# A change to a kernel

A Trainium2 kernel in raw Bass. Each change is traced through the code before it is run; then its result is given, and at the end why.

## The inputs

From the reference program:

~~~python
D_MODEL = 1024
BATCH = 1
SEQ = 256
DEPTH = 1
N_META = 16
BLOCK = 128
PREFIX = BLOCK
N_PAD = PREFIX - N_META
ATT_HEADS = 16
ATT_KV_HEADS = 2
ATT_GROUP = ATT_HEADS // ATT_KV_HEADS
ATT_HEAD_DIM = 64
WINDOW = 128
RET_HEADS = 4
RET_KEY_DIM = 128
RET_VALUE_DIM = 256
ATT_Q_W = ATT_HEADS * ATT_HEAD_DIM
ATT_KV_W = ATT_KV_HEADS * ATT_HEAD_DIM
RET_QK_W = RET_HEADS * RET_KEY_DIM
RET_V_W = RET_HEADS * RET_VALUE_DIM
GATE_W = 2 * D_MODEL
SPLIT_POINTS = (ATT_Q_W,
                ATT_Q_W + ATT_KV_W,
                ATT_Q_W + 2 * ATT_KV_W,
                ATT_Q_W + 2 * ATT_KV_W + RET_QK_W,
                ATT_Q_W + 2 * ATT_KV_W + 2 * RET_QK_W,
                ATT_Q_W + 2 * ATT_KV_W + 2 * RET_QK_W + RET_V_W,
                ATT_Q_W + 2 * ATT_KV_W + 2 * RET_QK_W + 2 * RET_V_W)
IN_WIDTH = ATT_Q_W + 2 * ATT_KV_W + 2 * RET_QK_W + 2 * RET_V_W + GATE_W
N_EXPERTS = 32
TOP_K = 4
D_FF = 1024
SWIGLU_ALPHA = 1.702
SWIGLU_LIMIT = 7.0
EPS = 1e-5
def setup_inputs(seed: int = 0) -> dict:
    key = jax.random.key(seed)
    ks = jax.random.split(key, 20)
    f32 = jnp.float32
    nrm = lambda k, s, sc: jax.random.normal(k, s, f32) * sc
    return {
        "x": nrm(ks[0], (BATCH, SEQ, D_MODEL), 1.0),
        "meta_tokens": nrm(ks[1], (N_META, D_MODEL), 1.0),
        "mix_norm_gain": 1.0 + nrm(ks[2], (DEPTH, D_MODEL), 0.02),
        "w_in": nrm(ks[3], (DEPTH, D_MODEL, IN_WIDTH), D_MODEL ** -0.5),
        "q_norm_gain": 1.0 + nrm(ks[4], (DEPTH, ATT_HEAD_DIM), 0.02),
        "k_norm_gain": 1.0 + nrm(ks[5], (DEPTH, ATT_HEAD_DIM), 0.02),
        "attn_sinks": nrm(ks[6], (DEPTH, ATT_HEADS), 0.5),
        "w_attn_branch": nrm(ks[7], (DEPTH, ATT_Q_W, D_MODEL), ATT_Q_W ** -0.5),
        "w_ret_branch": nrm(ks[8], (DEPTH, RET_V_W, D_MODEL), RET_V_W ** -0.5),
        "w_out": nrm(ks[9], (DEPTH, D_MODEL, D_MODEL), D_MODEL ** -0.5),
        "ffn_norm_gain": 1.0 + nrm(ks[10], (DEPTH, D_MODEL), 0.02),
        "w_router": nrm(ks[11], (DEPTH, D_MODEL, N_EXPERTS), D_MODEL ** -0.5),
        "b_router": nrm(ks[12], (DEPTH, N_EXPERTS), 0.01),
        "w_gate_up": nrm(ks[13], (DEPTH, N_EXPERTS, D_MODEL, 2 * D_FF), D_MODEL ** -0.5),
        "b_gate_up": nrm(ks[14], (DEPTH, N_EXPERTS, 2 * D_FF), 0.01),
        "w_down": nrm(ks[15], (DEPTH, N_EXPERTS, D_FF, D_MODEL), D_FF ** -0.5),
        "b_down": nrm(ks[16], (DEPTH, N_EXPERTS, D_MODEL), 0.01),
    }
def setup_inputs(seed=0):
    import zlib
    import numpy as np
    out = dict(_drawn_inputs(seed))
    spreads = {}
    factors = {'q_norm_gain': 6.981,
     'k_norm_gain': 4.021,
     'b_router': 3.115,
     'b_gate_up': 8.0,
     'b_down': 8.0}
    for name, (base, spread) in spreads.items():
        noise = np.random.default_rng([zlib.crc32(name.encode()), seed]).standard_normal(out[name].shape)
        drawn = base * np.exp(spread * noise) if base else spread * noise
        out[name] = __import__('jax').numpy.asarray(drawn.astype(out[name].dtype))
    for name, factor in factors.items():
        out[name] = (out[name] * factor).astype(out[name].dtype)
    return out
~~~

## The kernel

This version passes the check below. Parts that the changes do not touch are left out, as marked.

~~~python
from contextlib import ExitStack
import numpy as np
import concourse.bass as bass
from concourse import mybir
F32 = mybir.dt.float32
I32 = mybir.dt.int32
U32 = mybir.dt.uint32
ALU = mybir.AluOpType
ACT = mybir.ActivationFunctionType
AX = mybir.AxisListType
P = 128
D = 1024
KC = D // P
META, TOK = 16, 256
ALL = META + TOK
BLK = 128
HEADS, DH = 16, 64
PAIRS = HEADS // 2
RH, RDK, RDV = 4, 128, 256
EXPERTS, TOPK, FF = 32, 4, 1024
# ... lines 21 to 25 left out
CAP = 64
# ... lines 27 to 42 left out
CHUNKS = chunk_table()
AT = {c: i for i, c in enumerate(CHUNKS)}
CONST_COLS = {}
def _const_layout():
    at = 0
# ... lines 48 to 54 left out
PARAM_COLS = {}
def _param_layout():
    at = 0
# ... lines 58 to 63 left out
def constants():
    t = np.zeros((P, N_CONST), np.float64)
    def put(name, a):
        at, n = CONST_COLS[name]
# ... lines 68 to 93 left out
def build(nc, xT, mix_w, consts, params, b_down, w_gate_up, w_down, out):
    with ExitStack() as ctx:
        def sem(name):
            return ctx.enter_context(nc.semaphore(name))
# ... lines 98 to 101 left out
        def region(cols):
            at = cursor[0]
# ... lines 104 to 106 left out
        def cut(reg, at, shape, parts=P):
            n = int(np.prod(shape))
            v = reg[0:parts, at:at + n]
            if len(shape) == 2:
                return v.rearrange("p (a b) -> p a b", b=shape[1])
            if len(shape) == 3:
                return v.rearrange("p (a b c) -> p a b c", b=shape[1], c=shape[2])
            return v
        x_sb = cut(region(KC * ALL), 0, (KC, ALL))
        r_q = region(KC * TOK)
        qT, sig_rg, merged = (cut(r_q, 0, (KC, TOK)) for _ in range(3))
        u2tok = cut(r_q, 0, (2, D))
        at_att = cursor[0]
        r_att = region(KC * ALL)
        xsq, attT = cut(r_att, 0, (KC, ALL)), cut(r_att, 0, (PAIRS, TOK))
        e_gate, e_up = (cut(r_att, 1024 * i, (8, 2 * CAP)) for i in range(2))
        r_rg = region(KC * TOK)
        end_rg = cursor[0]
        rgT = cut(r_rg, 0, (KC, TOK))
        e_sig, e_act = (cut(r_rg, 1024 * i, (8, 2 * CAP)) for i in range(2))
        r_gate = region(4 * TOK)
        gate_sb, e_out = cut(r_gate, 0, (4, TOK)), cut(r_gate, 0, (D,))
        xeT_1 = cut(r_gate, 0, (KC, 2 * CAP))
        r_rq = region(RH * TOK + RH * ALL)
        rqT, rkT = cut(r_rq, 0, (RH, TOK)), cut(r_rq, RH * TOK, (RH, ALL))
        xeT = cut(r_rq, 0, (KC, 2 * CAP))
        rt = 1024
        logits, chosen, wgt, posm = (cut(r_rq, rt + 64 * i, (2, EXPERTS)) for i in range(4))
        top8 = cut(r_rq, rt + 256, (2, 8))
        top8i = cut(r_rq, rt + 272, (2, 8)).bitcast(U32)
        top8f = cut(r_rq, rt + 288, (2, 8))
        neg_top, wsum, wrec = (cut(r_rq, rt + 304 + 2 * i, (2,)) for i in range(3))
        n_max, n_over, n_tmp = (cut(r_rq, rt + 310 + i, (1,)) for i in range(3))
        over_i = cut(r_rq, rt + 314, (1,)).bitcast(I32)
        root_tok, r_tok = (cut(r_rq, rt + 348 + 2 * i, (2,)) for i in range(2))
        wgtT = cut(r_rq, rt + 352, (TOK,))
        r_rv = region(3 * D)
        k_two = cut(r_rv, 0, (ALL,))
# ... lines 145 to 152 stand in the diff
        prob = cut(r_p, 0, (2, 2, SCW))
        probT_meta = cut(r_p, 4 * SCW, (TOK,))
        probT = cut(r_p, 4 * SCW + 4 * BLK, (6, BLK))
        sel, selw, selwT = cut(r_p, 0, (2, 2 * CAP)), cut(r_p, 256, (2, 2 * CAP)), cut(r_p, 512, (TOK,))
        rs, rs_meta = cut(r_p, 0, (RH, 3 * BLK)), cut(r_p, RH * 3 * BLK, (RH, TOK))
        r_tmp = region(4 * 2 * TOK)
# ... lines 159 to 164 stand in the diff
        con = region(N_CONST)
        r_u = region(KC * ALL)
        u_sb, u2T = cut(r_u, 0, (KC, ALL)), cut(r_u, 0, (KC, TOK))
        small = region(96)
        q_norm, q_rho, q_slope = (cut(small, 32 * i, (2, PAIRS, 2)) for i in range(3))
        v_tok = region(2)
        hit = root[:, 0:2 * TOPK * EXPERTS].rearrange("p (t r e) -> p t r e", t=2, r=TOPK)
        soft = region(40)
        s_max, s_neg, s_sink, s_esink, s_sum, s_den, s_rec = (cut(soft, 4 * i, (2, 2)) for i in range(7))
        def const(name, parts=P):
            at, n = CONST_COLS[name]
            return con[0:parts, at:at + n]
# ... lines 177 to 179 left out
        def param(name):
            at, n = PARAM_COLS[name]
            return par[:, at:at + n]
        ones, ident = const("ones"), const("ident")
        decay = const("decay").rearrange("p (h q) -> p h q", h=RH)
        decay_meta = const("decay_meta", META).rearrange("p (h q) -> p h q", h=RH)
        sinks = param("sinks").rearrange("p (j x) -> p j x", x=2)
        w_rt = param("w_router").rearrange("p (k e) -> p k e", k=KC)
        b_gu = param("b_gate_up").rearrange("p (e c) -> p e c", e=EXPERTS)
        b_gu_quarter = param("b_gate_up").rearrange("p (e c a) -> p a (e c)", e=EXPERTS, a=4)
# ... lines 190 to 198 stand in the diff
        spare_landed = [sem(f"spare_landed{i}") for i in range(SPARES)]
        pair_landed = [sem(f"pair_landed{i}") for i in range(DOUBLES)]
        tail_landed = [sem(f"tail_landed{i}") for i in range(2)]
        x_in = [sem("x_in0"), sem("x_in1")]
# ... lines 203 to 220 left out
        ret_done, ret_sq, ret_stat, ret_root, ret_ready = (sem("ret_done"), sem("ret_sq"), sem("ret_stat"),
                                                          sem("ret_root"), sem("ret_ready"))
        ret_halved, meta_scored, meta_read = sem("ret_halved"), sem("meta_scored"), sem("meta_read")
        gate_sig = sem("gate_sig")
# ... lines 225 to 230 stand in the diff
        wgt_ready, wgt_turned, wgtT_ready = sem("wgt_ready"), sem("wgt_turned"), sem("wgtT_ready")
        sel_ready, selw_placed, selw_ready = sem("sel_ready"), sem("selw_placed"), sem("selw_ready")
        gu_used, dn_used, first_half = sem("gu_used"), sem("dn_used"), sem("first_half")
        bias_turned, bias_ready, added = sem("bias_turned"), sem("bias_ready"), sem("added")
        gathered, xe_ready = sem("gathered"), sem("xe_ready")
        half_gathered, half_ready = sem("half_gathered"), sem("half_ready")
# ... lines 237 to 247 left out
        def split_place(x, lo, hi):
            at = 2048 * x + lo
            return r_rv[:, at:at + hi - lo] if at < 3072 else r_gate[:, at - 3072:at - 3072 + hi - lo]
        def first_place(j):
            if j == 7:
                return spare[1], spare_landed[1], 16
            dst, arrived = homes[j]
            return dst, arrived, 16
# ... lines 256 to 281 left out
        def _(sp):
            for h in range(2):
                sp.dma_start(x_sb[:, 4 * h:4 * h + 4], xT[:, 4 * h:4 * h + 4]).then_inc(x_in[h], 16)
            for u in range(NU):
                if u >= SLOTS:
                    sp.wait_ge(proj_done, 2 * (u - SLOTS + 1))
                sp.dma_start(ring[:, u % SLOTS], mix_w[u]).then_inc(landed[u % SLOTS], 16)
# ... lines 289 to 294 left out
            def both_experts_source(lap, j):
                i, jj = divmod(j, 2)
                return w_gate_up[2 * lap:2 * lap + 2].rearrange("o (i p j) n -> p i j o n", i=4, j=2)[:, i, jj]
            def down_both_source(lap, g, i):
                return w_down[2 * lap:2 * lap + 2].rearrange("o (g p i j) n -> p g i o (j n)", g=2, i=2, j=2)[:, g, i]
            def slot_free(m, q):
                if q >= 8:
                    sp.wait_ge(gu_used, 8 * m + q + 1)
                elif q < 4:
                    sp.wait_ge(gu_used, 8 * m + q + 5)
# ... lines 305 to 315 stand in the diff
                    sp.dma_start(dst.rearrange("p (o n) -> p o n", o=2), both_experts_source(0, j)).then_inc(arrived, 16)
            def second_units():
                for q in range(12):
# ... lines 319 to 328 stand in the diff
                    else:
                        slot_free(0, q)
                    dst, arrived, _ = place(0, q)
                    if q < 4:
                        sp.dma_start(dst.rearrange("p (o n) -> p o n", o=2), both_experts_source(1, q)).then_inc(arrived, 16)
                    else:
                        src = gate_up_source(1, q) if q < 8 else down_source(0, q - 8)
                        sp.dma_start(dst, src).then_inc(arrived, 16)
            def pair_units(m, odd, lap, lap_before):
                for q in range(12):
                    dst, arrived, _ = place(m, q, odd)
                    slot_free(m, q)
                    src = gate_up_source(lap, q) if q < 8 else down_source(lap_before, q - 8)
                    sp.dma_start(dst, src).then_inc(arrived, 16)
            def last_gate_up_units(m):
                for q in range(8):
                    dst, arrived, _ = place(m, q, 0)
                    slot_free(m, q)
                    sp.dma_start(dst, gate_up_source(15, q)).then_inc(arrived, 16)
            def last_down_units(m, odd, lap, first_q, pieces):
                for n in range(4):
                    dst, arrived, _ = place(m, first_q + n, odd)
                    slot_free(m, first_q + n)
                    src = down_both_source(lap, n // 2, n % 2)
                    dst = dst.rearrange("p (o n) -> p o n", o=2)
                    if n == 3 and pieces == 2:
                        for jj in range(2):
                            part = slice(jj * D, (jj + 1) * D)
                            sp.dma_start(dst[:, :, part], src[:, :, part]).then_inc(tail_landed[jj], 16)
                    else:
                        sp.dma_start(dst, src).then_inc(arrived, 16)
# ... lines 360 to 362 left out
            sp.wait_ge(pairs_ready, 1)
            over = sp.value_load(over_i[0:1, :], min_val=0, max_val=48)
            last_m = sp.compute_val(over + 14)
            with sp.Fori(2, last_m, 2) as m:
                lap_0 = sp.compute_val(m & 15)
                lap_1 = sp.compute_val((m + 1) & 15)
                lap_2 = sp.compute_val((m + 2) & 15)
# ... lines 370 to 374 left out
            for b in range(4):
                sp.wait_ge(added, 4 * last_m + 5 + b)
                sp.dma_start(out[:, 2 * b:2 * b + 2], x_sb[:, 2 * b:2 * b + 2, META:ALL]).then_inc(stored, 16)
            sp.wait_ge(stored, 64)
# ... lines 379 to 385 stand in the diff
                    pe.wait_ge(landed[unit % SLOTS], 16 * (unit // SLOTS + 1))
                if c >= 2:
                    pe.wait_ge(proj_read, c - 1)
                if kind == "wa" and i == 0:
                    pe.wait_ge(att_read, PAIRS)
                if kind == "wr" and i == 0:
                    pe.wait_ge(ret_ready, RH)
                if kind == "out" and i == 0:
# ... lines 394 to 399 stand in the diff
                        rhs = rgT[:, k]
                    elif kind == "out":
                        rhs = merged[:, k]
                    elif kind in ("k", "v", "rk", "rv"):
                        rhs = u_sb[:, k]
                    else:
                        rhs = u_sb[:, k, META:ALL]
                    last = mm(ps[:, PROJ + half, 0:rhs.shape[-1]], w[:, k, half * P:(half + 1) * P], rhs,
                              start=(k == 0), stop=(k == KC - 1))
                last.then_inc(proj_done, 1)
            def mix_stats():
                for k in range(KC):
                    if k % 4 == 0:
                        pe.wait_ge(squared, k // 4 + 1)
                    last = mm(ps[:, SCORE, 0:ALL], one_in[:, 0:P], xsq[:, k], start=(k == 0), stop=(k == KC - 1))
                last.then_inc(mix_stat, 1)
            def mix_roots_by_token():
                pe.wait_ge(mix_root, 1)
                pe.wait_ge(early_in, 16)
                for b in range(2):
                    last = mm(ps[:, PV, 32 + b:33 + b], root[0:1, META + b * BLK:META + (b + 1) * BLK],
                              ones[0:1, 0:1], start=True, stop=True)
                last.then_inc(mix_stat, 1)
            def q_stats(j):
# ... lines 424 to 426 left out
                for b in range(2):
                    at = b * HEADS + 2 * j
# ... lines 429 to 457 left out
            def attend(j):
# ... lines 459 to 466 left out
                for x, f in enumerate(heads):
                    mm(ps[f, PV, 0:TOK], v_kv[:, 0, f], probT[:, 3 * x:3 * x + 2], start=False, stop=False,
                       skip_group_check=True)
                for x, f in enumerate(heads):
                    last = mm(ps[f, PV, BLK:TOK], v_kv[:, 1, f], probT[:, 3 * x + 2], start=False, stop=True,
                              skip_group_check=True)
                last.then_inc(att_done, 1)
            def turn_value(i):
                bank = PT_META + i % 2
                pe.wait_ge(proj_read, AT[("rv", i)] + 1)
# ... lines 477 to 481 left out
                turn(ps[:, bank, 2 * P:3 * P], t[:, META + BLK:ALL], ident).then_inc(rv_turned, 1)
# ... lines 483 to 491 left out
            def ret_scores_meta():
                pe.wait_ge(att_read, PAIRS)
                for h in range(RH):
                    bank = (SCORE + 1, PV)[h // 2]
# ... lines 496 to 509 left out
            def retain(h):
                bank = ret_bank(h)
                for v in range(2):
# ... lines 513 to 515 left out
                    last = mm(o[:, BLK:TOK], rv_tok[:, 1, f], rs[:, h, TOK:TOK + BLK], start=False, stop=True,
                              skip_group_check=True)
                last.then_inc(ret_done, 1)
            def ret_stats(h):
                pe.wait_ge(ret_halved, h + 1)
                bank = PT_META + h % 2
                if h >= 2:
                    pe.wait_ge(ret_root, h - 1)
                mm(ps[:, bank, 0:TOK], ones, sq[:, h % 2, 0:TOK], start=True, stop=True).then_inc(ret_stat, 1)
# ... lines 525 to 534 left out
            mm(ps[:, PT + 1, 0:ALL], const("heads2"), sq[:, 0, 0:ALL], start=True, stop=True).then_inc(k_stat, 1)
            pe.wait_ge(proj_read, AT[("v", 0)] + 1)
# ... lines 537 to 539 left out
            turn(ps[:, PT, P:2 * P], tmp[:, 1, META + BLK:ALL], ident).then_inc(v_turned, 1)
# ... lines 541 to 543 left out
            for i in range(PAIRS + 1):
# ... lines 545 to 550 left out
                project(c + 1)
                if i > 0:
                    attend(i - 1)
            project(AT[("ga", 2)])
            project(AT[("ga", 3)])
            for h in range(RH):
                project(AT[("rv", 2 * h)])
# ... lines 558 to 562 left out
                project(AT[("rv", 2 * h + 1)])
                turn_value(2 * h)
            project(AT[("wa", 0)])
            turn_value(2 * RH - 1)
            project(AT[("wa", 1)])
# ... lines 568 to 570 left out
            project(AT[("wa", 2)])
            ret_stats(0)
            retain(2)
            project(AT[("wa", 3)])
            ret_stats(1)
            retain(3)
            project(AT[("ga", 4)])
            ret_stats(2)
            project(AT[("ga", 5)])
# ... lines 580 to 628 stand in the diff
                              start=(t == 0), stop=(t == 1))
                return last
            def gather(bank):
                for k in range(KC):
                    last = gather_rows(bank, k)
                last.then_inc(gathered, 1)
            halves = (slice(0, CAP), slice(CAP, 2 * CAP))
# ... lines 636 to 639 left out
            def gate_up_both(j, home, columns, bank=GATE):
                if home is None:
                    pe.wait_ge(split_landed, 48)
                else:
                    w = landed_unit(home)
                for b in range(4):
                    for x, half in enumerate(halves):
                        at = x * 2048 + b * 512
                        last = mm(ps[half, bank + b], columns[:, j, half], split_place(x, b * 512, b * 512 + 512) if home is None else w[:, at:at + 512], start=(j == 0), stop=(j == 7))
                last.then_inc(gu_used, 1)
            def gate_up(i, where, columns, bank=GATE):
                w = [landed_unit(where(2 * i + x)) for x in range(2)]
                for jj in range(2):
                    j = 2 * i + jj
                    for b in range(4):
                        at = jj * 2048 + b * 512
                        for x, half in enumerate(halves):
                            last = mm(ps[half, bank + b], columns[:, j, half], w[x][:, at:at + 512],
# ... lines 658 to 685 left out
            def add_back_by_halves(m):
                for b in range(4):
                    pe.wait_ge(eout_ready, 2 * m + 1 + b // 2)
                    pe.wait_ge(added, 4 * m - 1 + b)
                    for c in range(2):
                        at = (2 * b + c) * P
                        last = mm(add_ps[:, b % 2, c], e_out[:, at:at + P], selwT, start=True, stop=True)
                    last.then_inc(summed, 1)
            def down_both(w, g, i, rows=(0, 1)):
                for b in range(2):
                    for jj in rows:
                        for x in range(2):
                            k = 4 * g + 2 * i + jj
                            at = 2048 * x + 1024 * jj + 512 * b
                            last = mm(ps[halves[x], DOWN + b], e_act[:, k, halves[x]], w[:, at:at + 512],
# ... lines 701 to 705 left out
            def add_back(m, with_bias=False):
                if with_bias:
                    pe.wait_ge(bdown_in, 16)
                for b in range(4):
                    if not (isinstance(m, int) and 4 * m + b < 2):
                        pe.wait_ge(added, 4 * m + b - 1)
                    for c in range(2):
                        at = (2 * b + c) * P
                        if with_bias:
# ... lines 715 to 724 stand in the diff
                for t in range(2):
                    last = turn(ps[0:EXPERTS, WT, t * P:(t + 1) * P], wgt[:, t], ident)
                last.then_inc(wgt_turned, 1)
                pe.wait_ge(sel_ready, 2)
                for c in range(4):
                    last = gather_rows(DOWN, c)
# ... lines 731 to 738 stand in the diff
                for c in range(4, KC):
                    last = gather_rows(GATE - 1, c)
                last.then_inc(gathered, 1)
                for j in (2, 3):
                    gate_up_both(j, place(0, j), xeT_1, DOWN)
                pe.wait_ge(xe_ready, 2)
                turn_hidden(0)
                for i in (2, 3):
                    gate_up(i, lambda q: place(0, q), xeT_1, DOWN)
            def pair(m, odd=None, last_pair=False):
                if not (isinstance(m, int) and m == 0):
                    pe.wait_ge(xe_ready, m + 2)
                    pe.wait_ge(up_biased, m + 1)
                    for i in range(4):
                        gate_up(i, lambda q: place(m, q, odd), xeT)
# ... lines 754 to 775 left out
                    pe.wait_ge(gate_read, m + 2)
                    gather(GATE)
                pe.wait_ge(selwT_ready, m + 1)
                pe.wait_ge(eout_ready, 2 * m + 2)
# ... lines 780 to 794 stand in the diff
            pair(1)
            with pe.Fori(2, last_m, 2) as m:
                pair(m, 0)
                pair(m + 1, 1)
# ... lines 799 to 812 left out
        def _(act):
            A = nc.scalar.activation
            act.dma_start(par[:, 0:KC], params[:, 0:KC]).then_inc(gain_in, 16)
            act.wait_ge(x_in[0], 16)
            A(xsq[:, 0:4], x_sb[:, 0:4], ACT.Square).then_inc(squared, 1)
            act.dma_start(con[:, 0:N_CONST_EARLY], consts[:, 0:N_CONST_EARLY]).then_inc(early_in, 16)
            act.wait_ge(x_in[1], 16)
            A(xsq[:, 4:8], x_sb[:, 4:8], ACT.Square).then_inc(squared, 1)
            act.dma_start(par[:, KC:N_PARAM], params[:, KC:N_PARAM]).then_inc(params_in, 16)
            act.wait_ge(early_in, 16)
            act.wait_ge(mix_stat, 1)
            A(root, ps[:, SCORE, 0:ALL], ACT.Sqrt, bias=const("eps"), scale=1.0 / D).then_inc(mix_root, 1)
            act.wait_ge(params_in, 16)
            act.wait_ge(proj_read, 1)
            A(sq[:, 0, 0:ALL], tmp[:, 0, 0:ALL], ACT.Square).then_inc(k_sq, 1)
            def query(j):
# ... lines 829 to 834 left out
                A(sq[:, j % 2, 0:TOK], ps[:, PROJ + c % 2, 0:TOK], ACT.Square).then_inc(q_sq, 1)
                act.wait_ge(proj_read, c)
                A(qT[:, j], ps[:, PROJ + c % 2, 0:TOK], ACT.Copy, scale=param("q_gain")).then_inc(proj_read, 1)
            act.dma_start(con[:, N_CONST_EARLY:N_CONST], consts[:, N_CONST_EARLY:N_CONST]).then_inc(late_in, 16)
            act.wait_ge(bias_zeros, 1)
            act.dma_start(b_dn[0:EXPERTS], b_down).then_inc(bdown_in, 16)
            query(0)
            act.wait_ge(mix_stat, 2)
            A(v_tok, ps[:, PV, 32:34], ACT.Square, scale=float(np.sqrt(DH * EPS))).then_inc(mix_root, 1)
            act.wait_ge(mix_r, 1)
            A(root, ps[:, PT + 1, 0:ALL], ACT.Sqrt, bias=const("eps"), scale=1.0 / DH).then_inc(k_root, 1)
# ... lines 846 to 849 left out
            A(v_kv, ps[:, PT, 0:2 * P].rearrange("p (c f) -> p c f", c=2), ACT.Copy).then_inc(v_ready, 1)
# ... lines 851 to 857 left out
            for i in range(PAIRS + 1):
                if i > 0:
# ... lines 860 to 864 left out
                    A(probT.rearrange("p (x c) q -> p x (c q)", x=2), ps[:, PT:PT + 2, 0:3 * BLK],
                      ACT.Copy).then_inc(turn_read, 1)
                if i < PAIRS:
# ... lines 868 to 873 left out
                    A(s_esink, s_sink, ACT.Exp).then_inc(exped, 1)
                if i > 0:
                    act.wait_ge(att_done, i)
                    A(attT[:, i - 1], ps[:, PV, 0:TOK], ACT.Copy).then_inc(att_read, 1)
            act.wait_ge(proj_read, AT[("ga", 3)] + 1)
            for h in range(RH):
                A(sig_rg[:, 2 * h:2 * h + 2], rgT[:, 2 * h:2 * h + 2], ACT.Sigmoid).then_inc(sig_done, 1)
            A(gate_sb, gate_sb, ACT.Sigmoid).then_inc(gate_sig, 4)
            def value_read(i):
                act.wait_ge(rv_turned, i + 1)
                bank = PT_META + i % 2
                f = slice(i * P, (i + 1) * P)
                A(rv_meta[0:META, f], ps[0:META, bank, 0:P], ACT.Copy)
                A(rv_tok[:, :, f], ps[:, bank, P:3 * P].rearrange("p (c f) -> p c f", c=2), ACT.Copy).then_inc(rv_read, 1)
# ... lines 888 to 892 left out
            def ret_square(h):
# ... lines 894 to 896 left out
                A(sq[:, h % 2], ps[:, ret_bank(h)], ACT.Square).then_inc(ret_sq, 1)
            def ret_sqrt(h):
# ... lines 899 to 901 left out
                A(root[:, 0:TOK], ps[:, PT_META + h % 2, 0:TOK], ACT.Sqrt, bias=const("eps"),
# ... lines 903 to 911 left out
            for kind in ("ga", "gr"):
                for i in range(4 if kind == "ga" else 0, KC):
                    act.wait_ge(proj_read, AT[(kind, i)] + 1)
# ... lines 915 to 924 stand in the diff
            act.wait_ge(top_ready, 1)
            for t in range(2):
                A(wgt[:, t], logits[:, t], ACT.Exp, bias=neg_top[:, t:t + 1]).then_inc(route_exp, 1)
            act.wait_ge(h_r, 1)
            for t in range(2):
                act.wait_ge(u2_turned, t + 1)
                A(u2tok[:, t].rearrange("p (i j f) -> p i j f", i=4, j=2),
                  ps[:, Y + 2 * t:Y + 2 * t + 2].rearrange("p b f -> p (b f)").rearrange("p (i f j) -> p i j f", i=4, j=2), ACT.Copy,
                  scale=r_tok[:, t:t + 1]).then_inc(u2tok_ready, 1)
            act.wait_ge(bias_turned, 1)
            A(b_gu.rearrange("p e (c j) -> p e c j", j=4), ps[:, BIAS].rearrange("p (j e c) -> p e c j", j=4, c=4),
              ACT.Copy).then_inc(bias_ready, 1)
            act.wait_ge(wgt_turned, 1)
            act.wait_ge(bias_zeros, 2)
            A(wgtT[0:EXPERTS], ps[0:EXPERTS, WT, 0:TOK], ACT.Copy).then_inc(wgtT_ready, 1)
            def raw_gate(n, bank=GATE):
                act.wait_ge(gu_used, 8 * n + 8)
                A(gu_raw[:, 0:8].rearrange("p (g j) f -> p g j f", g=2),
                  ps[:, bank:bank + 2].rearrange("p g (f j) -> p g j f", j=4), ACT.Copy).then_inc(raw_copied, 1)
            def gate_sigmoid(n):
                act.wait_ge(gate_ready, n + 1)
                A(e_sig, e_gate, ACT.Sigmoid, scale=ALPHA).then_inc(sig_ready, 1)
            def down_read(m):
                act.wait_ge(first_half, m + 1)
                A(e_out[:, 0:512], ps[:, DOWN], ACT.Copy).then_inc(eout_ready, 1)
                act.wait_ge(dn_used, 4 * m + 4)
                A(e_out[:, 512:D], ps[:, DOWN + 1], ACT.Copy).then_inc(eout_ready, 1)
            def weights_read(m):
                act.wait_ge(selw_turned, m + 1)
                A(selwT, ps[:, ADD, 0:TOK], ACT.Copy).then_inc(selwT_ready, 1)
            act.wait_ge(pairs_ready, 1)
# ... lines 956 to 976 left out
        def _(dve):
            V = nc.vector
            steps = [0]
            def link(ins):
                steps[0] += 1
                ins.then_inc(vec_step, 1)
                dve.wait_ge(vec_step, steps[0])
# ... lines 984 to 990 left out
            V.reciprocal(r_mix, root).then_inc(mix_r, 1)
            dve.wait_ge(mix_r, 1)
            def evict(c, dst):
                n = dst.shape[-1]
                dve.wait_ge(proj_done, c + 1)
                V.tensor_tensor(dst, ps[:, PROJ + c % 2, 0:n], r_mix[:, ALL - n:ALL], ALU.mult).then_inc(proj_read, 1)
# ... lines 997 to 1002 left out
            V.scalar_tensor_tensor(k_two, tmp[:, 0, 0:ALL], param("k_gain"), root, ALU.mult, ALU.mult).then_inc(k_ready, 1)
# ... lines 1004 to 1049 left out
            for h in range(RH):
# ... lines 1051 to 1071 left out
                link(V.tensor_tensor(rgT[:, 2 * h:2 * h + 2], rgT[:, 2 * h:2 * h + 2], sig_rg[:, 2 * h:2 * h + 2], ALU.mult))
            def ret_out(h):
                bank = (SCORE, SCORE + 1, PT + 1, PV)[h]
                dve.wait_ge(ret_root, h + 1)
                rr = tmp[:, 0, 0:TOK]
                link(V.reciprocal(rr, root[:, 0:TOK]))
                g = rgT[:, 2 * h:2 * h + 2]
                link(V.tensor_tensor(g, g, rr.rearrange("p (o t) -> p o t", o=1).to_broadcast([P, 2, TOK]), ALU.mult))
                V.tensor_tensor(g, g, ps[:, bank].rearrange("p (v t) -> p v t", v=2), ALU.mult).then_inc(ret_ready, 1)
            def merge(c):
# ... lines 1082 to 1086 left out
                elif kind == "wa":
# ... lines 1088 to 1090 left out
                elif kind == "wr":
                    dve.wait_ge(gate_sig, KC + i + 1)
                    dve.wait_ge(proj_done, c + 1)
                    gated = tmp[:, (i + 1) % 2, 0:TOK]
                    link(V.tensor_tensor(gated, b, gate_sb[:, i % 4], ALU.mult))
                    V.tensor_tensor(merged[:, i], merged[:, i], gated, ALU.add).then_inc(proj_read, 1)
                elif kind == "out":
                    dve.wait_ge(proj_done, c + 1)
                    h = x_sb[:, i, META:ALL]
                    V.tensor_tensor(h, h, b, ALU.add).then_inc(proj_read, 1)
# ... lines 1101 to 1106 stand in the diff
                if c == AT[("ga", 4)]:
                    ret_out(1)
                if c == AT[("ga", 5)]:
# ... lines 1110 to 1117 stand in the diff
            dve.wait_ge(logit_folded, 1)
            for t in range(2):
                last = V.scalar_tensor_tensor(logits[:, t], folded[:, t * EXPERTS:(t + 1) * EXPERTS], r_tok[:, t:t + 1],
                                              param("b_router"), ALU.mult, ALU.add)
            link(last)
            for t in range(2):
                last = V.max(top8[:, t], logits[:, t])
            link(last)
# ... lines 1126 to 1128 left out
            link(last)
            link(V.tensor_scalar(top8f, top8i, 1.0, None, ALU.add))
            i32 = const("from_1")[:, 0:EXPERTS].rearrange("p (a b e) -> p a b e", a=1, b=1)
            link(V.tensor_tensor(hit, i32.to_broadcast([P, 2, TOPK, EXPERTS]),
                                 top8f[:, :, 0:TOPK].rearrange("p t (r o) -> p t r o", o=1).to_broadcast(
                                     [P, 2, TOPK, EXPERTS]), ALU.is_equal))
            link(V.tensor_tensor(hit[:, :, 0:2], hit[:, :, 0:2], hit[:, :, 2:4], ALU.add))
            V.tensor_tensor(chosen, hit[:, :, 0], hit[:, :, 1], ALU.add).then_inc(chosen_ready, 1)
            dve.wait_ge(chosen_ready, 1)
            dve.wait_ge(route_exp, 2)
            link(V.tensor_tensor(wgt, wgt, chosen, ALU.mult))
            link(V.tensor_reduce(wsum, wgt, AX.X, ALU.add))
            dve.wait_ge(counted, 1)
            pos = ps[:, COUNT, 0:2 * EXPERTS].rearrange("p (t e) -> p t e", t=2)
            link(V.scalar_tensor_tensor(posm, pos, 1.0, chosen, ALU.add, ALU.mult))
# ... lines 1144 to 1161 left out
            def columns_read(n, columns, bank):
                dve.wait_ge(gathered, n + 1)
                V.tensor_copy(columns.rearrange("p (b c) s -> p b (c s)", b=2), ps[:, bank:bank + 2]).then_inc(xe_ready, 1)
            def hidden(n, lap, raw=GATE):
                def link(ins, k):
                    ins.then_inc(vec_step, 1)
                    dve.wait_ge(vec_step, 2 * n + step0 + k)
                def biased(out, bank, half, sem_read, sem_value):
                    for b in range(2):
                        at = 8 * half + 4 * b
# ... lines 1172 to 1180 left out
                if isinstance(n, int) and n == 0:
                    dve.wait_ge(gathered, 2)
                    V.tensor_copy(xeT_1[:, 4:8].rearrange("p c s -> p (c s)"), ps[:, GATE]).then_inc(xe_ready, 1)
# ... lines 1184 to 1187 left out
                link(V.tensor_scalar(e_up, e_up, LIMIT, -LIMIT, ALU.min, ALU.max), 1)
                link(V.scalar_tensor_tensor(e_up, e_up, 1.0, e_gate, ALU.add, ALU.mult), 2)
# ... lines 1190 to 1193 left out
            def add_up(groups):
                for b in range(4):
                    dve.wait_ge(summed, groups + b + 1)
                    h = x_sb[:, 2 * b:2 * b + 2, META:ALL]
                    V.tensor_tensor(h, h, add_ps[:, b % 2], ALU.add).then_inc(added, 1)
            def pair(m, last_pair):
                weigh(m, m & 15, (m >> 4) & 3)
                if not last_pair:
                    select((m + 2) & 15, ((m + 2) >> 4) & 3)
                hidden(m + 1, (m + 1) & 15)
                if not last_pair:
# ... lines 1205 to 1222 stand in the diff
            over = dve.value_load(over_i[0:1, :], min_val=0, max_val=48)
            last_m = dve.compute_val(over + 14)
# ... lines 1225 to 1231 stand in the diff
            select(2, 0)
            hidden(1, 1, DOWN)
            columns_read(2, xeT, GATE)
            add_up(0)
# ... lines 1236 to 1291 left out
~~~

## The check

Each version is built for the chip and then run in the instruction-level simulator with its race detector on. The run must end, and the outputs must be finite and agree with the reference within bounds. A version can fail by a data race, a semaphore race, a deadlock, NaN or inf, wrong values, a read of memory that it has not written, or a refusal by the build. The simulator fills memory that was never written with NaN and refuses most reads of bytes that still belong to an earlier tile.

## Change 1, to the kernel above

~~~diff
--- before.py
+++ after.py
@@ -145,8 +145,6 @@
         v_kv = cut(r_rv, 2 * ALL, (2, P))
         v_meta = cut(r_rv, 2 * ALL + 2 * P, (P,))
         rv_tok, rv_meta = cut(r_rv, 0, (2, D)), cut(r_rv, 2 * D, (D,))
-        hsq = cut(r_rv, 0, (KC, TOK))
-        part_sq, part_logit = (cut(r_rv, KC * TOK + i * TOK, (TOK,)) for i in range(2))
         gu_raw = cut(r_rv, 0, (16, P))
         r_p = region(2 * 2 * SCW + 4 * BLK + 6 * BLK)
         end_p = cursor[0]
@@ -159,6 +157,8 @@
         tmp, sq = (cut(r_tmp, 1024 * i, (2, 2 * TOK)) for i in range(2))
         r_mix = region(ALL)
         root = region(ALL)
+        hsq = cut(r_rq, 0, (KC // 2, TOK))
+        part_sq, part_logit = cut(r_rq, rt + 608, (TOK,)), r_mix[:, 0:TOK]
         par = region(N_PARAM)
         b_dn = cut(region(D), 0, (D,))
         at_con = cursor[0]
@@ -190,9 +190,10 @@
         slopes = const("slopes").rearrange("p (b j x) -> p b j x", b=2, x=2)
         ps = ctx.enter_context(nc.psum_tensor("ps", [P, 8, 512], F32))
         PROJ, SCORE, PT_META, PT, PV = 0, 2, 4, 5, 7
-        COUNT, WT, LOGIT, BIAS = 2, 6, 3, 1
+        COUNT, WT, LOGIT, BIAS = 2, 6, 3, 7
         GATE, UP, DOWN, ADD, Y = 0, 2, 4, 6, 4
         folded, folded_sq = ps[:, COUNT, TOK:TOK + 2 * EXPERTS], ps[:, PROJ, 0:2]
+        totals = ps[:, WT, TOK:TOK + EXPERTS]
         add_ps = ps[:, ADD:ADD + 2, :].rearrange("p b (c t) -> p b c t", t=TOK)
         landed = [sem(f"landed{i}") for i in range(SLOTS)]
         split_landed = sem("split_landed")
@@ -225,6 +226,7 @@
         h_sq, h_root, h_r, u2_ready = sem("h_sq"), sem("h_root"), sem("h_r"), sem("u2_ready")
         u2_turned, u2tok_ready = sem("u2_turned"), sem("u2tok_ready")
         parts_read, logit_read = sem("parts_read"), sem("logit_read")
+        routed, totalled = sem("routed"), sem("totalled")
         h_folded, logit_folded = sem("h_folded"), sem("logit_folded")
         logit_done, top_ready, route_exp = sem("logit_done"), sem("top_ready"), sem("route_exp")
         chosen_ready, counted, pairs_ready = sem("chosen_ready"), sem("counted"), sem("pairs_ready")
@@ -305,11 +307,16 @@
                 else:
                     sp.wait_ge(dn_used, 4 * m + q - 7)
             def first_units():
-                for j in (0, 1, 2, 3, 7, 4, 5):
+                for j in (0, 1, 2, 3, 7, 6, 4, 5):
                     if j < 3:
                         sp.wait_ge(proj_done, 2 * (27 + 2 * j + 1))
                     elif j in (3, 7):
                         sp.wait_ge(proj_read, AT[("wr", KC - 1)] + 1)
+                    elif j == 6:
+                        src = both_experts_source(0, 6)
+                        for x, (lo, hi) in ((0, (0, 2048)), (1, (0, 1024)), (1, (1024, 2048))):
+                            sp.dma_start(split_place(x, lo, hi), src[:, x, lo:hi]).then_inc(split_landed, 16)
+                        continue
                     else:
                         sp.wait_ge(proj_done, 2 * (33 + 2 * (j - 4) + 1))
                     dst, arrived, _ = first_place(j)
@@ -319,10 +326,6 @@
                     if q == 0:
                         sp.wait_ge(proj_done, 2 * NU)
                     elif q == 1:
-                        sp.wait_ge(logit_folded, 1)
-                        src = both_experts_source(0, 6)
-                        for x, (lo, hi) in ((0, (0, 2048)), (1, (0, 1024)), (1, (1024, 2048))):
-                            sp.dma_start(split_place(x, lo, hi), src[:, x, lo:hi]).then_inc(split_landed, 16)
                         sp.wait_ge(u2_turned, 2)
                     elif q < 8:
                         sp.wait_ge(gu_used, q - 1)
@@ -379,7 +382,7 @@
         @block.tensor
         def _(pe):
             mm, turn = nc.tensor.matmul, nc.tensor.transpose
-            def project(c):
+            def project(c, halfway=None):
                 kind, i = CHUNKS[c]
                 unit, half = divmod(c, 2)
                 if half == 0:
@@ -394,6 +397,8 @@
                     pe.wait_ge(proj_read, c)
                 w = ring[:, unit % SLOTS].rearrange("p (k n) -> p k n", k=KC)
                 for k in range(KC):
+                    if k == KC // 2 and halfway is not None:
+                        halfway()
                     if kind == "wa":
                         rhs = attT[:, k]
                     elif kind == "wr":
@@ -580,49 +585,55 @@
             ret_stats(3)
             for c in range(AT[("ga", 5)] + 1, AT[("out", 0)]):
                 project(c)
-            def route(g):
-                pe.wait_ge(u2_ready, 4 * g + 4)
-                for i in range(4):
+            def route(g, n):
+                pe.wait_ge(u2_ready, 4 * g + n)
+                for i in range(n):
                     mm(ps[EXPERTS * i:EXPERTS * (i + 1), LOGIT, 0:TOK], w_rt[:, 4 * g + i], u2T[:, 4 * g + i],
-                       start=(g == 0), stop=(g == 1), skip_group_check=True)
-                pe.wait_ge(h_sq, 4 * g + 4)
-                for i in range(4):
-                    last = mm(ps[EXPERTS * i:EXPERTS * (i + 1), COUNT, 0:TOK], ones[:, 0:EXPERTS], hsq[:, 4 * g + i],
-                              start=(g == 0), stop=(g == 1), skip_group_check=True)
+                       start=(g == 0), stop=(g == 1 or i == 3), skip_group_check=True)
+                pe.wait_ge(h_sq, 4 * g + n)
+                for i in range(n):
+                    last = mm(ps[EXPERTS * i:EXPERTS * (i + 1), COUNT, 0:TOK], ones[:, 0:EXPERTS], hsq[:, i],
+                              start=(g == 0), stop=(g == 1 or i == 3), skip_group_check=True)
                 return last
+            def route_seventh():
+                route(1, 3).then_inc(logit_done, 1)
             for k in range(KC):
-                project(AT[("out", k)])
+                project(AT[("out", k)], route_seventh if k == 7 else None)
                 if k == 5:
-                    route(0)
-            route(1).then_inc(logit_done, 1)
+                    route(0, 4).then_inc(routed, 1)
             def turn_tokens(t):
                 for k in range(KC):
                     last = turn(ps[:, Y + 2 * t + k // 4, (k % 4) * P:(k % 4 + 1) * P], u2T[:, k, t * P:(t + 1) * P], ident)
                 last.then_inc(u2_turned, 1)
             fold = const("fold")
-            turn_tokens(0)
             pe.wait_ge(parts_read, 1)
             for t in range(2):
-                last = mm(folded_sq[:, t:t + 1], part_sq[:, t * P:(t + 1) * P], fold[:, 0:1],
-                          start=True, stop=True)
-            last.then_inc(h_folded, 1)
+                mm(folded_sq[:, t:t + 1], part_sq[:, t * P:(t + 1) * P], fold[:, 0:1], start=(t == 0), stop=False,
+                   skip_group_check=True)
             pe.wait_ge(logit_read, 1)
             for t in range(2):
-                last = mm(folded[:, t * EXPERTS:(t + 1) * EXPERTS], part_logit[:, t * P:(t + 1) * P], fold,
-                          start=True, stop=True)
+                mm(folded[:, t * EXPERTS:(t + 1) * EXPERTS], part_logit[:, t * P:(t + 1) * P], fold, start=(t == 0),
+                   stop=False, skip_group_check=True)
+            pe.wait_ge(u2_ready, KC)
+            for t in range(2):
+                last = mm(folded[:, t * EXPERTS:(t + 1) * EXPERTS], u2T[:, KC - 1, t * P:(t + 1) * P], w_rt[:, KC - 1],
+                          start=False, stop=True, skip_group_check=True)
             last.then_inc(logit_folded, 1)
+            pe.wait_ge(h_sq, KC)
+            for t in range(2):
+                last = mm(folded_sq[:, t:t + 1], hsq[:, 3, t * P:(t + 1) * P], ones[:, 0:1], start=False, stop=True,
+                          skip_group_check=True)
+            last.then_inc(h_folded, 1)
+            turn_tokens(0)
             turn_tokens(1)
-            for j in range(4):
-                for a in range(4):
-                    last = mm(ps[EXPERTS * a:EXPERTS * (a + 1), BIAS, j * P:(j + 1) * P],
-                              ident.rearrange("p (i j) -> p j i", j=4)[:, j], b_gu_quarter[:, a], start=True, stop=True)
-            last.then_inc(bias_turned, 1)
             pe.wait_ge(chosen_ready, 1)
-            mm(ps[:, COUNT, 0:EXPERTS], const("tri"), chosen[:, 0], start=True, stop=True)
-            mm(ps[:, COUNT, EXPERTS:2 * EXPERTS], ones, chosen[:, 0], start=True, stop=False)
-            mm(ps[:, COUNT, EXPERTS:2 * EXPERTS], const("tri"), chosen[:, 1], start=False, stop=True)
-            mm(ps[:, COUNT, 2 * EXPERTS:3 * EXPERTS], ones, chosen[:, 0], start=True, stop=False)
-            mm(ps[:, COUNT, 2 * EXPERTS:3 * EXPERTS], ones, chosen[:, 1], start=False, stop=True).then_inc(counted, 1)
+            mm(ps[:, COUNT, 0:2 * EXPERTS], const("tri"), chosen.rearrange("p t e -> p (t e)"), start=True, stop=False,
+               skip_group_check=True)
+            mm(ps[:, COUNT, EXPERTS:2 * EXPERTS], ones, chosen[:, 0], start=False, stop=True,
+               skip_group_check=True).then_inc(counted, 1)
+            for t in range(2):
+                last = mm(totals, ones, chosen[:, t], start=(t == 0), stop=(t == 1))
+            last.then_inc(totalled, 1)
             def gather_rows(bank, k):
                 for t in range(2):
                     last = mm(ps[:, bank + k // 4, (k % 4) * P:(k % 4 + 1) * P], u2tok[:, t, k * P:(k + 1) * P], sel[:, t],
@@ -715,10 +726,22 @@
                             mm(add_ps[:, b % 2, c], b_dn[:, at:at + P], wgtT, start=True, stop=False)
                         last = mm(add_ps[:, b % 2, c], e_out[:, at:at + P], selwT, start=not with_bias, stop=True)
                     last.then_inc(summed, 1)
+            def turn_biases():
+                for j in range(4):
+                    for a in range(4):
+                        last = mm(ps[EXPERTS * a:EXPERTS * (a + 1), BIAS, j * P:(j + 1) * P],
+                                  ident.rearrange("p (i j) -> p j i", j=4)[:, j], b_gu_quarter[:, a], start=True, stop=True)
+                last.then_inc(bias_turned, 1)
             def first_pair():
                 pe.wait_ge(half_ready, 1)
-                for j in range(7):
+                gate_up_both(0, first_place(0), xeT)
+                for c in range(4, KC):
+                    last = gather_rows(DOWN, c)
+                last.then_inc(gathered, 1)
+                pe.wait_ge(half_ready, 2)
+                for j in range(1, 7):
                     if j == 4:
+                        turn_biases()
                         pe.wait_ge(xe_ready, 1)
                     gate_up_both(j, first_place(j) if j != 6 else None, xeT)
                 pe.wait_ge(wgt_ready, 1)
@@ -731,8 +754,10 @@
                 last.then_inc(half_gathered, 1)
                 gate_up_both(7, first_place(7), xeT)
             def second_gate_up():
-                pe.wait_ge(half_ready, 2)
+                pe.wait_ge(half_ready, 3)
                 pe.wait_ge(wgtT_ready, 1)
+                pe.wait_ge(bias_ready, 1)
+                pe.wait_ge(pairs_ready, 1)
                 for j in range(2):
                     gate_up_both(j, place(0, j), xeT_1, DOWN)
                 pe.wait_ge(raw_copied, 2)
@@ -780,15 +805,12 @@
                 add_back(m, isinstance(m, int) and m == 1)
             pe.wait_ge(u2tok_ready, 2)
             pe.wait_ge(sel_ready, 1)
-            for k in range(KC):
+            for k in range(4):
                 last = gather_rows(DOWN, k)
-                if k == 3:
+                if k % 2 == 1:
                     last.then_inc(half_gathered, 1)
-            last.then_inc(gathered, 1)
-            pe.wait_ge(bias_ready, 1)
             first_pair()
             second_gate_up()
-            pe.wait_ge(pairs_ready, 1)
             over = pe.value_load(over_i[0:1, :], min_val=0, max_val=48)
             last_m = pe.compute_val(over + 14)
             pair(0)
@@ -915,10 +937,13 @@
                     A(gate_sb[:, i % 4], gate_sb[:, i % 4], ACT.Sigmoid).then_inc(gate_sig, 1)
             A(s_esink, s_den, ACT.Sqrt)
             for k in range(KC):
+                if k == 4:
+                    act.wait_ge(routed, 1)
+                if k == KC - 1:
+                    act.wait_ge(logit_done, 1)
+                    A(part_sq, ps[:, COUNT, 0:TOK], ACT.Copy).then_inc(parts_read, 1)
                 act.wait_ge(proj_read, AT[("out", k)] + 1)
-                A(hsq[:, k], x_sb[:, k, META:ALL], ACT.Square).then_inc(h_sq, 1)
-            act.wait_ge(logit_done, 1)
-            A(part_sq, ps[:, COUNT, 0:TOK], ACT.Copy).then_inc(parts_read, 1)
+                A(hsq[:, k % 4], x_sb[:, k, META:ALL], ACT.Square).then_inc(h_sq, 1)
             act.wait_ge(h_folded, 1)
             A(root_tok, folded_sq, ACT.Sqrt, bias=const("eps"),
               scale=1.0 / D).then_inc(h_root, 1)
@@ -1101,6 +1126,9 @@
                     dve.wait_ge(proj_read, c + 1)
                     V.tensor_scalar(u2T[:, i], h, param("ffn_gain")[:, i:i + 1], None, ALU.mult).then_inc(u2_ready, 1)
             for c in range(AT[("wa", 0)], len(CHUNKS)):
+                if c == AT[("out", KC - 1)]:
+                    dve.wait_ge(logit_done, 1)
+                    V.tensor_copy(part_logit, ps[:, LOGIT, 0:TOK]).then_inc(logit_read, 1)
                 merge(c)
                 if c == AT[("wa", 3)]:
                     ret_out(0)
@@ -1110,8 +1138,6 @@
                     ret_out(2)
                 if c == AT[("ga", 5)] + 1:
                     ret_out(3)
-            dve.wait_ge(logit_done, 1)
-            V.tensor_copy(part_logit, ps[:, LOGIT, 0:TOK]).then_inc(logit_read, 1)
             dve.wait_ge(h_root, 1)
             V.reciprocal(r_tok, root_tok).then_inc(h_r, 1)
             dve.wait_ge(h_r, 1)
@@ -1205,18 +1231,21 @@
                     columns_read(m + 2, xeT, GATE)
                 add_up(4 * m)
             select(0, 0)
+            for i in range(2):
+                dve.wait_ge(half_gathered, i + 1)
+                V.tensor_copy(xeT[:, 2 * i:2 * i + 2].rearrange("p c s -> p (c s)"),
+                              ps[:, DOWN, 2 * i * P:2 * (i + 1) * P]).then_inc(half_ready, 1)
             link(V.reciprocal(wrec, wsum))
             V.tensor_scalar(wgt[:, 0], wgt[:, 0], wrec[:, 0:1], None, ALU.mult)
             V.tensor_scalar(wgt[:, 1], wgt[:, 1], wrec[:, 1:2], None, ALU.mult).then_inc(wgt_ready, 1)
-            link(V.tensor_reduce(n_max, ps[:, COUNT, 2 * EXPERTS:3 * EXPERTS], AX.X, ALU.max))
+            dve.wait_ge(totalled, 1)
+            link(V.tensor_reduce(n_max, totals, AX.X, ALU.max))
             link(V.tensor_scalar(n_over, n_max, float(CAP), 16.0, ALU.is_gt, ALU.mult))
             for r in (2, 3):
                 link(V.tensor_scalar(n_tmp, n_max, float(r * CAP), 16.0, ALU.is_gt, ALU.mult))
                 link(V.tensor_tensor(n_over, n_over, n_tmp, ALU.add))
             V.tensor_copy(over_i, n_over).then_inc(pairs_ready, 1)
             step0 = steps[0]
-            dve.wait_ge(half_gathered, 1)
-            V.tensor_copy(xeT[:, 0:4].rearrange("p c s -> p (c s)"), ps[:, DOWN]).then_inc(half_ready, 1)
             dve.wait_ge(gathered, 1)
             V.tensor_copy(xeT[:, 4:8].rearrange("p c s -> p (c s)"), ps[:, DOWN + 1]).then_inc(xe_ready, 1)
             dve.wait_ge(pairs_ready, 1)
@@ -1225,7 +1254,7 @@
             dve.wait_ge(wgt_ready, 1)
             dve.wait_ge(bias_ready, 1)
             select(1, 0)
-            dve.wait_ge(half_gathered, 2)
+            dve.wait_ge(half_gathered, 3)
             V.tensor_copy(xeT_1[:, 0:4].rearrange("p c s -> p (c s)"), ps[:, DOWN]).then_inc(half_ready, 1)
             hidden(0, 0)
             weigh(0, 0, 0)
~~~

### Trace

1. The diff, in order.
 - `hsq` goes from `r_rv` to `r_rq` columns 0 to 1023 with 4 slots. `part_sq` goes to `r_rq` 1632 to 1887, and `part_logit` to `r_mix[:, 0:256]`.
 - `BIAS` goes from bank 1 to bank 7. New `totals` is bank 6 (`WT`), columns 256 to 287.
 - New semaphores are `routed` and `totalled`.
 - SP: the split load of unit 6 moves into `first_units`, and the `logit_folded` wait goes.
 - PE: `project` gains `halfway`, `route` gains `n`, the fold matmuls accumulate chunk 7, and the bias turn moves.
 - PE: the counts become two matmuls plus `totals`, and the gather splits into 2 + 2 + 4 rows.
 - `half_ready` counts rise by one, and `second_gate_up` gains `bias_ready` and `pairs_ready`.
 - ACT: `hsq[:, k % 4]`, a `routed` wait, and `part_sq` before the last square.
 - DVE: `part_logit` before the last merge, two xeT copies, and `totals` in the reduce.

2. Space and life of `hsq`, `part_sq`, `part_logit`. `r_rq` has 1024 + 1088 = 2112 columns, so 1632 + 256 = 1888 fits, and `wgtT` ends at 1024 + 352 + 256 = 1632, so they touch without overlap. `rqT` and `rkT` were read by PE before the out projections, and ACT's first `hsq` write follows `proj_read` of out 0, hence a later PE completion. `xeT` also starts at column 0, but its first write needs `half_gathered`, which follows the last `hsq` matmul on PE. `r_mix` is written by DVE at out 7, after the DVE evictions shown. Nothing is found in the printed lines.

3. Reuse of `hsq` slots. k = 4 writes slot 0 after `act.wait_ge(routed, 1)`, which the last matmul of `route(0, 4)` raises after it has read slots 0 to 3. k = 7 writes slot 3, last read in that same route. Slots 0 to 2 of k = 4, 5, 6 are read by `route(1, 3)` after `h_sq` 7. This closes.

4. Does the halfway call deadlock? Out 7 reaches k = 4 and PE waits for `u2_ready` 7 and `h_sq` 7. DVE gives the seventh `u2_ready` in merge of out 6, and ACT the seventh square after `proj_read` of out 6; neither needs the rest of out 7. `logit_done` then releases ACT and DVE, and PE finishes out 7 alone. The open group is in bank 1; the route uses banks 2 and 3. No cycle.

5. Fold arithmetic. Quadrants 0, 1, 2 hold k pairs (0,4), (1,5), (2,6); quadrant 3 holds k = 3, closed by `i == 3`. Chunk 7 is added through `u2T[:, KC - 1]` and `hsq[:, 3]`. In bank 2, t = 0 has `start=True`, which clears the bank's bits; t = 1 finds its columns clear and overwrites; both then accumulate. This agrees with the Trainium skill on PSUM, where `first_mm` clears bits over the whole bank but leaves data. ACT had finished reading bank 2, by `parts_read`, and bank 0's DVE read of out 6 precedes `u2_ready` 7. The values are right.

6. Split load of unit 6. It writes `r_rv` 0 to 3071 and `r_gate` 0 to 1023 after j = 7 waited `proj_read` for wr 7. The DVE increment there follows the linked read of `gate_sb`, and `rv_tok` reads precede those projections on PE. `hsq` no longer lives in `r_rv`. This closes.

7. The counts. `tri` times both token blocks fills columns 0 to 63, then `ones` times block 0 adds onto 32 to 63: start once, bits set, accumulate. `folded` in the same bank was consumed before `chosen_ready`. Correct.

8. `totals` in bank 6. The PE order is `turn_tokens(0)`, `turn_tokens(1)`, `pe.wait_ge(chosen_ready, 1)`, the counts, then `last = mm(totals, ones, chosen[:, t], ...)`. `turn_tokens(1)` writes `Y + 2 + k // 4`, that is banks 6 and 7; k = 2 and 3 fill bank 6 columns 256 to 511. ACT reads them in `ps[:, Y + 2 * t:Y + 2 * t + 2]` for t = 1, all of banks 6 and 7. `totals` is bank 6, columns 256 to 287, so the bytes overlap. Is that ACT read complete before PE writes?

9. The only PE wait between the transposes and `totals` is `chosen_ready`. DVE raises it from `hit`, after `logits`, `top8` and the index search. ACT's order is: wait `top_ready`, two Exp, wait `h_r`, copy t = 0, copy t = 1. Lines 1126 to 1128 of DVE are left out; `neg_top` with `top_ready` and a two-line loop producing `top8i` and the following `last` have to fall in them, which accounts for all three. No printed line makes `chosen_ready` follow ACT's `u2tok_ready`. PE's `pe.wait_ge(u2tok_ready, 2)` stands after `totals`, just before the gather. Previously nothing wrote banks 4 to 7 before that wait.

10. Timing does not save it. After `top_ready` DVE has a handful of operations on at most 256 elements. ACT has two Exp and two copies of 1024 elements, each near 1 µs by the Trainium skill's ScalarE page. PE's write is likely to land before or during the second copy. It is a write unordered with a read of the same PSUM bytes.

11. The gather split. `for k in range(4)` writes bank 4 and increments `half_gathered` at k = 1, then goes straight on to k = 2 and 3 in columns 256 to 511 of bank 4. DVE, released at 1, copies `ps[:, DOWN, 0:256]`, the same bank and quadrants. Nothing holds PE's rows 2 and 3 until that copy ends. The Trainium skill's PSUM page says a TensorE write and a VectorE read of one bank and quadrant collide even at disjoint columns. A second conflict.

12. `turn_tokens`-style writes of `wgt` go to bank 6 columns 0 to 255 after `wgt_ready`. DVE reads `totals` in bank 6 just after raising `wgt_ready`, and `pairs_ready` is awaited only in `second_gate_up`. Another bank pair without an order, though several expert passes may separate them in time.

13. Remaining places. `turn_biases` writes bank 7 after `u2tok_ready` 2, so BIAS itself is safe from ACT's token copy. The first `gate_up_both` writes bank 2 after `half_ready` 1, which follows DVE's linked read of `pos`. `half_gathered` 3 and `half_ready` 3 match the two early copies plus the xeT_1 copy. `second_gate_up` waits `bias_ready` and `pairs_ready` before banks 4 to 7 are overwritten. These close.

14. Weighing. Nothing points to a build refusal or a deadlock. The first fault met is the `totals` matmul into bank 6, unordered with ACT's copy of the token transposes on every schedule; the gather split in bank 4 follows. Both are of the race kind, and the forecast is that the detector stops the run on a data race in PSUM.

Verdict before the run: it fails with a data race (chance of passing: 4 in 100).

### Result

The version failed with a data race.

~~~text
PsumBankConflict: PSUM bank conflict (core 0): PE WRITE(ps) and the earlier Activation READ(ps) both use PSUM bank 6, partitions 0-31, and nothing orders them: the earlier instruction is Activation instruction #152 and engine PE is only synchronized with Activation instructions through #148.
Prior Instruction I-3020 : ACT Activation wait:S[u2_turned]>=2 out=[dt.float32@arena_set+3200:[[28320, 128], [1, 1024]]] in=[dt.float32@ps_set+3072:[[4096, 128], [256, 4], [1, 2], [2, 128]], 0, dt.float32@arena_set+10847:[[28320, 128], [1, 1]], 0] func=ActivationFunctionType.Copy  update:S[u2tok_ready]++1
Current Instruction I-1618 :  PE Matmult out=[dt.float32@ps_set+3328:[[4096, 128], [1, 32]]] in=[dt.float32@arena_set+10560:[[28320, 128], [1, 32]], dt.float32@arena_set+22050:[[28320, 128], [1, 128]]] start_tensor_calc=True stop_tensor_calc=False tile_size=(128, 128) tile_position=(0, 0) 
~~~

## Trying a fix

Steps 8 and 9 found it: PE writes `totals` in bank 6 at `ps_set+3328`; Activation #152 reads from `ps_set+3072`, and PE knows Activation only through #148. A `u2tok_ready` wait belongs before `totals`. Steps 11 and 12 name two further bank conflicts, mended with `half_ready` and `pairs_ready`.

~~~diff
--- before.py
+++ after.py
@@ -632,4 +632,5 @@
             mm(ps[:, COUNT, EXPERTS:2 * EXPERTS], ones, chosen[:, 0], start=False, stop=True,
                skip_group_check=True).then_inc(counted, 1)
+            pe.wait_ge(u2tok_ready, 2)
             for t in range(2):
                 last = mm(totals, ones, chosen[:, t], start=(t == 0), stop=(t == 1))
@@ -746,4 +747,5 @@
                     gate_up_both(j, first_place(j) if j != 6 else None, xeT)
                 pe.wait_ge(wgt_ready, 1)
+                pe.wait_ge(pairs_ready, 1)
                 for t in range(2):
                     last = turn(ps[0:EXPERTS, WT, t * P:(t + 1) * P], wgt[:, t], ident)
@@ -807,4 +809,6 @@
             pe.wait_ge(sel_ready, 1)
             for k in range(4):
+                if k == 2:
+                    pe.wait_ge(half_ready, 1)
                 last = gather_rows(DOWN, k)
                 if k % 2 == 1:
~~~

Each bank is now read out before PE writes it again: 6 by ACT, 4 by DVE, 6 by DVE. None of the three waits depends on later PE work: the token copies need `top_ready` and `h_r`, the first xeT copy needs `half_gathered` 1, and `pairs_ready` needs `totalled` and `half_gathered` 2. No count changes. The remaining risk is a reuse conflict behind left-out lines, such as the moved buffers or the earlier split load. Chance of passing: 83 in 100.

The patched version passed the check.

The pass confirms the three waits together, each untested alone; the patched version was not run on a chip. The `u2tok_ready` wait cures the reported fault. The cause's "two further bank conflicts" is wrong for step 12: `xe_ready` 1 already ordered that pair, so the `pairs_ready` wait is redundant. Given up: `totals` before the token copies end, and gather rows 2 and 3 overlapping the first xeT copy.

## Why change 1 failed

The deciding rule is the message's: two engines in one bank and the same partitions need an order. Before the change these counts stood in `ps[:, COUNT, 2 * EXPERTS:3 * EXPERTS]`, bank 2, which the token copy does not read. A chip can be harmed too: token values not yet copied can be overwritten, and the Trainium skill's PSUM page gives an error and wrong data for overlapping accesses. Chip timing: not run.

The trace in hindsight. The forecast was right. Steps 8 and 9 decided it.

Step 12 is false: "Another bank pair without an order". PE passes `pe.wait_ge(xe_ready, 1)` at j = 4, and in the failing version DVE raises `xe_ready` after the linked reduce of `totals`, so the `wgt` turn is ordered behind it.

Step 9's "Previously nothing wrote banks 4 to 7 before that wait" is too wide: `turn_tokens` wrote them; nothing did between the transposes and the wait. Step 9 also guessed at left-out DVE lines, and step 10's timing is not run.

Step 11's conflict in bank 4 follows from the printed lines, but no run reported it; the patched version orders it with `pe.wait_ge(half_ready, 1)` before row 2.

To carry over. When a change moves a matmul output into another PSUM bank, or signals part of a bank early, list every other engine that still uses that bank in the same 32-partition quadrants, and find the wait that puts each such access before the new write; disjoint columns are not enough.
